# A change to a kernel

A Trainium2 kernel in raw Bass. Each change is traced through the code before it is run; then its result is given, and at the end why.

## The inputs

From the reference program:

~~~python
D_MODEL = 1024
BATCH = 1
SEQ = 256
DEPTH = 2
CHUNK = 64
D_CONV = D_MODEL // 4
CONV_WIDTH = 31
SB_HEAD_DIM = 64
D_SB = D_MODEL // 2
N_SB_HEADS = D_SB // SB_HEAD_DIM
RET_HEAD_DIM = 64
D_RET = D_MODEL // 4
N_RET_HEADS = D_RET // RET_HEAD_DIM
D_MIX = D_CONV + D_SB + D_RET
D_IN_PROJ = 2 * D_CONV + 3 * D_SB + 4 * D_RET
D_FF = ((8 * D_MODEL // 3 + 127) // 128) * 128
Q_BLOCK = 128
ROPE_BASE = 10000.0
EPS = 1e-6
GRID_W = 64
CTX_LEN = 256
N_HEADS = 8
Q_LORA = 384
KV_LORA = 256
QK_NOPE = 64
QK_ROPE = 32
V_HEAD = 64
ATTN_SCALE = (QK_NOPE + QK_ROPE) ** -0.5
HY_WIDTH = 512
HY_EMB = 17
HY_FILTER_HIDDEN = 64
HY_DECAY_MIN = -math.log(1e-2) / 1.5
HY_DECAY_MAX = -math.log(1e-2) / 0.3
D_FF_2 = 2816
N_EXPERTS = 8
TOP_K = 2
N_DENSE = (DEPTH + 1) // 2
N_MOE = DEPTH // 2
KV_START = Q_LORA
HY_START = KV_START + KV_LORA + QK_ROPE
GATE_START = HY_START + 3 * HY_WIDTH
IN_COLS = GATE_START + 2 * D_MODEL
_drawn_inputs = setup_inputs
def setup_inputs(seed=0):
    out = dict(first_inputs(seed))
    for name, value in second_inputs(seed + 1).items():
        if name != "x":
            out[name + "_2"] = value
    return out
def setup_inputs(seed=0):
    import zlib
    import numpy as np
    out = dict(_drawn_inputs(seed))
    spreads = {}
    factors = {'ffn1_norm': 2.791,
     'conv_ln_g': 4.416,
     'conv_ln_b': 5.982,
     'ret_norm_g': 5.092,
     'ffn2_norm': 4.08,
     'ctx_2': 3.856,
     'norm1_g_2': 3.638,
     'norm2_g_2': 4.852,
     'q_norm_g_2': 8.0,
     'kv_norm_g_2': 8.0,
     'w_uk_2': 2.801,
     'hy_short_b_2': 4.221,
     'hy_b1_2': 8.0,
     'hy_b2_2': 5.566,
     'hy_freq_2': 8.0,
     'hy_decay_2': 4.145,
     'final_g_2': 2.843}
    for name, (base, spread) in spreads.items():
        noise = np.random.default_rng([zlib.crc32(name.encode()), seed]).standard_normal(out[name].shape)
        drawn = base * np.exp(spread * noise) if base else spread * noise
        out[name] = __import__('jax').numpy.asarray(drawn.astype(out[name].dtype))
    for name, factor in factors.items():
        out[name] = (out[name] * factor).astype(out[name].dtype)
    return out
~~~

## The kernel

This version passes the check below. Parts that the changes do not touch are left out, as marked.

~~~python
from contextlib import ExitStack
import math
import concourse.bass as bass
from concourse import mybir
import numpy as np
F32 = mybir.dt.float32
F32R = mybir.dt.float32r
ALU = mybir.AluOpType
ACT = mybir.ActivationFunctionType
AX = mybir.AxisListType
T = 256
D = 1024
KT = D // 128
FF = 2816
NF = FF // 128
HALF = T // 2
EPS = 1e-6
CONV_W = 31
IN2 = 4256
HY0 = 672
GATE0 = 2208
NE = 8
ITEMS = 2 * NE
# ... lines 24 to 30 stand in the diff
TWO_PI_HI = 6.28125
TWO_PI_LO = 2 * math.pi - TWO_PI_HI
PI_BELOW = 3.1415925
PER = {
    ("pe", "items"): {"act_to_pe": 3, "dve_to_pe": 16},
    ("act", "items"): {"pe_to_act": 9, "dve_to_act": 1},
# ... lines 37 to 46 left out
AT = {x: i for i, x in enumerate(FFN)}
GROUP = 512
GROUPS = [min(GROUP, FF - c) for c in range(0, FF, GROUP)]
# ... lines 50 to 82 left out
def program(nc, A, out):
    with ExitStack() as ctx:
# ... lines 85 to 89 left out
        raw = sb("raw", [128, RAW, 1024])
        wlo = nc.alloc_sbuf_tensor_at("wlo", [128, RAW, 1024], F32R, offset=raw_at)
        whi = sb("whi", [128, SPLIT, 1024], F32R)
        S = sb("scratch", [128, 6144])
        X = sb("X", [128, KT, T])
        C = sb("C", [128, KT, T])
# ... lines 96 to 101 left out
        G = nc.alloc_sbuf_tensor_at("gscratch", [128, 2 * KT * T], F32, offset=g_at)
        m_at = nc.sbuf_base
        M = sb("M", [128, 42 * 256])
# ... lines 105 to 134 left out
        rows = S[:, 0:640].rearrange("p (a b) -> p a b", b=128)
# ... lines 136 to 138 left out
        MOD = sb("MOD", [128, 2, 48, 2])
# ... lines 140 to 145 left out
        def m(a, n):
            return M[:, a * 256:(a + n) * 256].rearrange("p (n t) -> p n t", t=T)
        CA, CB = m(0, 2), m(2, 2)
        QK1 = m(4, 8)
        V1 = M[:, 12 * 256:16 * 256].rearrange("p (a n) -> p a n", a=2)
        QKR = m(16, 4)
        VR = M[:, 20 * 256:22 * 256].rearrange("p (a n) -> p a n", a=2)
        GR = m(22, 2)
        rcos = M[:, 24 * 256:25 * 256]
        rsin = M[:, 25 * 256:26 * 256]
        DR = M[:, 26 * 256:32 * 256].rearrange("p (h n) -> p h n", h=4)
        VP = M[:, 32 * 256:32 * 256 + 2 * 288].rearrange("p (i n) -> p i n", i=2)
# ... lines 158 to 160 left out
        KTt = M[0:96, 18 * 256:34 * 256].rearrange("p (h n) -> p h n", h=8)
        V2 = M[:, 34 * 256:42 * 256].rearrange("p (a n) -> p a n", a=4)
        kept = nc.dram_tensor("kept", (128, 5 * 512), F32).ap()
        ACC = ctx.enter_context(nc.psum_tensor("ACC", [128, KT, T], F32))
        W = ctx.enter_context(nc.psum_tensor("W", [128, 4, 512], F32))
# ... lines 166 to 171 left out
        landed = [sem(f"landed{s}") for s in range(RAW)]
# ... lines 173 to 183 left out
        mod_landed = [sem(f"mod_landed{s}") for s in range(MODS)]
        mod_used, rows_ready, rows_turned = (sem(n) for n in ("mod_used", "rows_ready", "rows_turned"))
        proj_out, conv_step = sem("proj_out"), sem("conv_step")
        z_ready, z_taken, soft, cum_in, cum_ready, cum_taken, w_ready, y_ready, y_high, y_split = (
            sem(n) for n in ("z_ready", "z_taken", "soft", "cum_in", "cum_ready", "cum_taken", "w_ready", "y_ready",
# ... lines 189 to 197 left out
        def ffn_units(wg, wu, u0, wd):
            us = []
            for kind, f in FFN:
                if kind == "down":
                    us.append((wd[f * 128:(f + 1) * 128, :].rearrange("p (k n) -> p k n", k=KT), KT, 128))
                else:
                    us.append(cols(wg if kind == "gate" else wu, (u0 if kind == "up" else 0) + f * 128, 128))
            return us
# ... lines 206 to 222 left out
        def in2_units(l, full):
            w = A["w_in_2"][l]
            at = ([0, 128, 256] if full else []) + KV_UNITS + ([HY0 + 128 * i for i in range(12)] if full else [])
            return [cols(w, a, 128) for a in at]
        def qkv_units(l, full):
            us = [cols(A["w_uq_2"][l], h * 96, 96, 3) for h in range(8)] if full else []
            us += [cols(A["w_uk_2"][l], j * 128, 128, 2) for j in range(4)]
            return us + [cols(A["w_uv_2"][l], j * 128, 128, 2) for j in range(4)]
        def merge_units(l):
            us = []
            for n in range(KT):
                us += [cols(A["w_in_2"][l], GATE0 + n * 128, 128), cols(A["w_in_2"][l], GATE0 + D + n * 128, 128),
                       cols(A["w_br_attn_2"][l], n * 128, 128, 4), cols(A["w_br_hy_2"][l], n * 128, 128, 4)]
            return us
        def in1_units(l):
            w = A["mix_w_in"][l]
            at = [128 * n for n in range(4)]
            for half in range(2):
                at += [512 + 256 * half, 640 + 256 * half, 1024 + 256 * half, 1152 + 256 * half]
            at += [2048 + 128 * n for n in range(4)]
            us = [cols(w, a, 128) for a in at]
            us += [cols(w[512 * a:512 * a + 512], 2560, 256, 4) for a in range(2)]
            us += [cols(w, 2816 + 128 * n, 128) for n in range(2)]
            return us + [cols(w[256 * a:256 * a + 256], 1536, 512, 2) for a in range(4)]
        def out1_units(l):
            w = A["mix_w_out"][l]
# ... lines 249 to 254 left out
        PHASES1 = (("ffn1", FFU), ("in", IN1), ("out", KT), ("ffn2", FFU))
        MIXES = (("c0", 0, True), ("x0", 0, True), ("c1", 1, False), ("x1", 1, True))
# ... lines 257 to 262 left out
        for inst, l, full in MIXES:
            phases = [("ffx", FFU), ("ffc", FFU)] if inst == "c1" else []
            phases += [(inst + "in", 18 if full else 3), (inst + "qkv", 16 if full else 8)]
            phases += [(inst + "merge", 32), (inst + "out", KT)] if full else []
# ... lines 267 to 271 left out
        SUMS = {x: 3 * i for i, x in enumerate((("ffn1", 0), ("out", 0), ("ffn2", 0), ("ffn1", 1), ("out", 1),
                                                      ("ffn2", 1), "ffx", "ffc"))}
        def bank(h):
            return W[:, h, :] if h < 4 else ACC[:, 2 * (h - 4):2 * (h - 4) + 2, :].rearrange("p a t -> p (a t)")
        SZ, SE = (S[:, i * 3072:(i + 1) * 3072].rearrange("p (h n) -> p h n", h=8) for i in range(2))
        ACC4 = ACC[:, :, :].rearrange("p (b x) t -> p b (x t)", x=2)
        YT = W[:, :, :].rearrange("p b (x t) -> p (b x) t", x=2)
        RT = TT[:, :, :].rearrange("p (a j) t -> p a j t", a=2)
# ... lines 280 to 287 stand in the diff
        KF = S[:, 2816:5376].rearrange("p (f n) -> p f n", f=5)
        w1s, w2s, zs = S[0:17, 5376:5440], S[0:64, 5440:5504], S[0:17, 5504:5760]
        fq, b1c, b2c = (S[0:64, c:c + 1] for c in (5760, 5761, 5762))
        negt = S[:, 5763:5765]
        HH = G[:, 0:2048].rearrange("p (a s n) -> p a s n", a=2, s=2)
        u_s, k_s, s_s = (G[0:64, c:c + 256] for c in (0, 256, 512))
        DECAY = G[:, 2048:3072]
        HSUM = G[:, 2048:3072].rearrange("p (a n) -> p a n", a=2)
        w3 = G[0:64, 3072:4096]
        ENV = TT[:, :, :].rearrange("p (a s x) t -> p a s (x t)", a=2, s=2)
        ZT = G[:, 0:1024].rearrange("p (a n) -> p a n", a=2)
        TMP = G[:, 1024:2048].rearrange("p (a n) -> p a n", a=2)
        YF = G[:, 2048:4096].rearrange("p (f n) -> p f n", f=4)
        P2 = S[:, 2816:3840].rearrange("p (a n) -> p a n", a=2)
        PT2 = S[:, 3840:4864].rearrange("p (a n) -> p a n", a=2)
        ROT = S[:, 4864:5376].rearrange("p (a t) -> p a t", a=2)
        QROT = S[:, 2816:4864].rearrange("p (a b t) -> p a b t", a=4, b=2)
# ... lines 305 to 313 left out
        for inst, l, full in MIXES:
# ... lines 315 to 323 left out
        CONSTS = ((tri[:, :], "k_tri"), (blk[:, :], "k_blk"), (perm64[:, :], "k_perm64"),
                  (perm96[:, :], "k_perm96"), (selk[:, :, :], "k_selk"), (mask[:, :], "k_mask"), (mcos[:, :], "k_mcos"),
                  (msin[:, :], "k_msin"), (M[:, 24 * 256:26 * 256], "k_ret"), (M[:, 26 * 256:32 * 256], "k_decay"),
# ... lines 327 to 333 left out
        for l in range(2):
            at = 0
            for k in ("ffn1_norm", "mix_norm", "ffn2_norm", "conv_b", "conv_ln_g", "conv_ln_b", "ret_norm_g"):
                at = row(l, at, vec(A[k][l]))
            at = row(l, at, A["conv_w"][l].rearrange("w (a b) -> (w a) b", b=128))
            assert at == 94
            row(2, 48 * l, vec(A["b_mod_2"][l]))
        at = 0
        for k in ("norm1_g_2", "norm2_g_2", "q_norm_g_2", "kv_norm_g_2", "hy_short_b_2", "hy_bias_2"):
            for l in range(2):
                at = row(3, at, vec(A[k][l]))
        for k in (A["final_norm"], A["final_g_2"], A["c_2"][0], A["c_ctx_2"]):
# ... lines 346 to 348 left out
        for l in range(2):
            at = row(4, at, A["hy_short_w_2"][l].rearrange("w (a b) -> (w a) b", b=128))
# ... lines 351 to 354 left out
        def _(sp):
            def load(g, unit, i=None):
                src, kt, nn = unit
                item = 0 if i is None else i * FFU
                if g >= RAW:
                    sp.wait_ge(weight_used, g - RAW + 1 + item)
                s = g % RAW
                sp.dma_start(raw[:, s, 0:kt * nn].rearrange("p (k n) -> p k n", k=kt), src).then_inc(landed[s], 16)
            def stream(name, units, then={}):
                assert sizes[name] == len(units), name
                for n, unit in enumerate(units):
                    load(start[name] + n, unit)
                    if n in then:
                        mods(*then[n])
# ... lines 369 to 379 stand in the diff
                             A[name][0].rearrange("(a p) d -> p a d", p=128)).then_inc(vectors_in, 16)
            for dst, src in vectors[:HALF_V]:
# ... lines 382 to 412 stand in the diff
                e = sp.value_load(plan[0:1, bass.ds(q + 16, 1)], min_val=0, max_val=NE - 1)
                return item_units(*(lay(A[k].rearrange("o e k n -> (o e) k n"), e)
                                    for k in ("moe_w_gate_2", "moe_w_up_2", "moe_w_down_2")))
            units = expert(0)
            for n in range(RAW):
                load(MOE + n, units[n])
            n_items = sp.value_load(plan[0:1, 40:41], min_val=1, max_val=ITEMS)
            with sp.Fori(0, n_items) as i:
                units = expert(i)
                for n in range(RAW, FFU):
                    load(MOE + n, units[n], i)
                units = expert(i + 1)
                for n in range(RAW):
                    load(MOE + FFU + n, units[n], i)
        NT = 10
        @block.gpsimd
        def _(pool):
# ... lines 430 to 432 left out
            for dst, name in CONSTS:
                const(dst, A[name])
            const(rt[:, :, :], A["moe_router_2"][0].rearrange("(k p) e -> p k e", p=128))
            for inst, l, full in MIXES:
                if full:
                    pool.wait_ge(dve_to_pool, heard.next("dve_to_pool"))
                    if inst == "x0":
                        pool.dma_start(S[:, 0:2816], A["k_dft"]).then_inc(table_in, 16)
                        pool.wait_ge(dve_to_pool, heard.next("dve_to_pool"))
                        pool.wait_ge(kept_out, 16)
                        pool.dma_start(S[:, 2816:5376], kept).then_inc(kept_in, 16)
                        continue
                    for dst, src in ((S[:, 0:2816], A["k_dft"]), (w3, A["hy_w3_2"][l]),
                                     (DECAY, A["hy_decay_2"][l].rearrange("a b -> (a b)").partition_broadcast(128)),
                                     (w1s, A["hy_w1_2"][l]), (w2s, A["hy_w2_2"][l]), (zs, A["k_hyz"]), (negt, A["k_negt"]),
                                     (fq, A["hy_freq_2"][l].rearrange("(a b) -> a b", b=1)),
                                     (b1c, A["hy_b1_2"][l].rearrange("(a b) -> a b", b=1)),
                                     (b2c, A["hy_b2_2"][l].rearrange("(a b) -> a b", b=1))):
                        pool.dma_start(dst, src).then_inc(table_in, 16)
                    if inst == "c0":
                        pool.wait_ge(act_to_pool, heard.next("act_to_pool"))
                        pool.dma_start(kept, S[:, 2816:5376]).then_inc(kept_out, 16)
            for a in range(2):
                pool.wait_ge(act_to_pool, heard.next("act_to_pool"))
                pool.dma_start(out[0, a * 128:(a + 1) * 128, :], S[:, a * 1024:(a + 1) * 1024]).then_inc(stored, 16)
            pool.wait_ge(stored, 32)
        @block.tensor
        def _(pe):
# ... lines 461 to 464 left out
            def mm3(o, wh, wl, xh, xl, start, stop, swap=False):
                for i, (a, b) in enumerate(((wh, xh), (wh, xl), (wl, xh))):
# ... lines 467 to 470 left out
            def linear(p, units, x, to, token_major=(), by_tile=False, group=None):
                N = len(units)
                for n, (kt, nn) in enumerate(units):
                    if group is not None and n == 2:
                        turn_rows(group, ACC4[:, 0, :])
# ... lines 476 to 478 left out
                    wh, wl = whi[:, (p + n) % SPLIT, :], wlo[:, (p + n) % RAW, :]
# ... lines 480 to 493 left out
                    if not squared:
                        pe.wait_ge(act_to_pe, heard.next("act_to_pe"))
                    last = f32(o, ones[:, :], TT[:, k, :], k == 0, k == kt - 1)
                last.then_inc(pe_to_act, 1)
            def modulate(group, k0, k1, o):
# ... lines 499 to 505 stand in the diff
                    last.then_inc(mod_used, 2)
            def turn_rows(group, o):
                pe.wait_ge(rows_ready, group + 1)
                for n in range(4):
                    w = slice(n * 128, (n + 1) * 128)
                    last = nc.tensor.transpose(o[:, w], MR[:, w], ident[:, :])
                last.then_inc(rows_turned, 1)
            def ffn(name, group=None):
                p = start[name]
                for n, (kind, f) in enumerate(FFN):
                    if group is not None and n == 3:
                        turn_rows(group, W[:, 3, :])
                    pe.wait_ge(weight_split, p + n + 1)
                    wh, wl = whi[:, (p + n) % SPLIT, :], wlo[:, (p + n) % RAW, :]
                    if kind == "down":
                        pe.wait_ge(dve_to_pe, heard.next("dve_to_pe"))
                        for d in range(KT):
                            w = slice(d * 128, (d + 1) * 128)
                            last = mm3(ACC[:, d, :], wh[:, w], wl[:, w], hhi[:, f % 2, :], hlo[:, f % 2, :],
                                       f == 0 and d % 2 == 0, f == NF - 1)
                            if f == NF - 1 and d in (1, 3, 5):
                                last.then_inc(sum_ready, 1)
                    else:
                        o = W[:, f % 3, 0:T] if kind == "gate" else W[:, f % 3, T:2 * T]
                        for k in range(KT):
                            if n == 0:
                                pe.wait_ge(dve_to_pe, heard.next("dve_to_pe"))
                            last = mm3(o, wh[:, k * 128:(k + 1) * 128], wl[:, k * 128:(k + 1) * 128],
                                       Hhi[:, k, :], Hlo[:, k, :], k == 0, k == KT - 1)
                    last.then_inc(weight_used, 1)
            def mix1(l):
                p, outs = start["in", l], OUTS * l
                def split(n):
                    pe.wait_ge(weight_split, p + n + 1)
                    return whi[:, (p + n) % SPLIT, :], wlo[:, (p + n) % RAW, :]
# ... lines 541 to 559 left out
                def scores(i):
# ... lines 561 to 563 left out
                    for b in range(4):
                        h = 4 * i + b
                        q, k = QK1[side(h), h // 2, :], QK1[side(h), 4 + h // 2, :]
                        f32(ACC4[:, b, 0:256], k[:, 0:128], q, True, False)
                        mm(ACC4[:, b, 0:128], identR[:, :], negR[:, :], start=False, stop=True, skip_group_check=True)
                        f32(ACC4[:, b, 256:384], k[:, 128:256], q[:, 128:256], True, False)
                        last = mm(ACC4[:, b, 256:384], identR[:, :], negR[:, :], start=False, stop=True,
                                  skip_group_check=True)
                    last.then_inc(z_ready, 1)
                def sums(i):
# ... lines 574 to 577 left out
                    for b in range(4):
                        h = 4 * i + b
                        f32(ACC4[:, b, 0:256], tri[:, :], SE[:, h, 0:256], True, False)
                        f32(ACC4[:, b, 128:256], ones[:, :], SE[:, h, 256:384], False, True)
                        last = f32(ACC4[:, b, 256:384], tri[:, :], SE[:, h, 256:384])
                    last.then_inc(cum_ready, 1)
                def values(i):
# ... lines 585 to 590 left out
                    last.then_inc(y_ready, 1)
# ... lines 592 to 597 left out
                def ret_scores():
                    pe.wait_ge(cum_taken, 2 * l + 2)
                    for h in range(4):
                        q, k = QKR[side(h), h // 2, :], QKR[side(h), 2 + h // 2, :]
                        f32(ACC4[:, h, 0:256], k[:, 0:128], q)
                        last = f32(ACC4[:, h, 256:384], k[:, 128:256], q[:, 128:256])
# ... lines 604 to 610 left out
                        last = f32(W[side(h), 2, at + 128:at + T], VR[:, 1, v], DS[:, h, 256:384], False, True)
                    last.then_inc(ret_out, 1)
                def mean(o2, o, ret_in, conv_in):
                    f32(o2, blk[:, :], ret_in.rearrange("p a t -> p (a t)"))
                    for i in range(2):
                        last = f32(o, ones[:, :], conv_in[:, i, :], i == 0, i == 1)
# ... lines 617 to 623 stand in the diff
                    column(n)
                scores(1)
                column(13)
                sums(0)
                column(14)
                column(15)
# ... lines 630 to 653 left out
                for n, k in enumerate(OUT_ORDER):
# ... lines 655 to 726 left out
                pe.wait_ge(dve_to_pe, heard.next("dve_to_pe"))
                for c in range(4):
                    for f in range(4):
                        last = f32(W[:, c, 0:T], YF[:, f, c * 128:(c + 1) * 128], ginv[:, f, :], f == 0, f == 3)
                last.then_inc(pe_to_dve, 1)
            def mix2(inst, full):
# ... lines 733 to 739 stand in the diff
                for kt in ([3] if full else []) + [2]:
                    norm(kt)
                for _ in range(5 if full else 2):
                    pe.wait_ge(dve_to_pe, heard.next("dve_to_pe"))
                linear(start[inst + "qkv"], QKV(full),
                       lambda n: (Ghi, Glo) if full and n < 8 else (Ghi[:, 3:5, :], Glo[:, 3:5, :]),
# ... lines 746 to 754 left out
                hyena(inst == "x0")
                pe.wait_ge(dve_to_pe, heard.next("dve_to_pe"))
                linear(start[inst + "merge"], MERGE,
# ... lines 758 to 779 left out
            def item(i):
                pe.wait_ge(act_to_pe, heard.next("act_to_pe"))
                for n, (kind, g, j) in enumerate(ITEM):
# ... lines 783 to 789 left out
                    wh, wl = whi[:, (MOE + n) % SPLIT, :], wlo[:, (MOE + n) % RAW, :]
# ... lines 791 to 831 left out
            for k in range(KT):
                for a in range(2):
                    src = TOKENS + a * D + k * 128
                    last = nc.tensor.transpose(ACC[:, k, a * 128:(a + 1) * 128], S[:, src:src + 128], ident[:, :])
            last.then_inc(pe_to_act, 1)
            for t, n in enumerate((94, 94, 96, 106, 72)):
                last = nc.tensor.transpose(W[:, t // 4, t % 4 * 128:t % 4 * 128 + n], rows[0:n, t, :], ident[0:n, 0:n])
            last.then_inc(pe_to_dve, 1)
            pe.wait_ge(dve_to_pe, heard.next("dve_to_pe"))
            for k in range(KT):
                for a in range(2):
                    src = TOKENS + 2048 + a * D + k * 128
                    last = nc.tensor.transpose(W[:, k // 2, k % 2 * T + a * 128:k % 2 * T + a * 128 + 128],
                                               S[:, src:src + 128], ident[:, :])
# ... lines 846 to 868 stand in the diff
                pe.wait_ge(dve_to_pe, heard.next("dve_to_pe"))
            for a in range(2):
                for k in range(KT):
                    for i, h in enumerate((Hhi, Hlo)):
                        last = f32(W[:, 0, a * NE:(a + 1) * NE], h[:, k, a * 128:(a + 1) * 128].bitcast(F32), rt[:, k, :],
                                   k == 0 and i == 0, k == KT - 1 and i == 1)
            last.then_inc(pe_to_dve, 1)
            pe.wait_ge(dve_to_pe, heard.next("dve_to_pe"))
            for i, h in enumerate((Hhi, Hlo)):
# ... lines 878 to 917 left out
        def _(act):
# ... lines 919 to 927 left out
            def upto(n, end=MOE):
                while done[0] < min(n, end):
                    g = done[0]
                    act.wait_ge(landed[g % RAW], 16 * (g // RAW + 1))
                    if g >= SPLIT:
                        act.wait_ge(weight_used, g - SPLIT + 1)
                    A_(whi[:, g % SPLIT, 0:LONG[g]], raw[:, g % RAW, 0:LONG[g]], ACT.Copy).then_inc(weight_high, 1)
                    done[0] += 1
            def linear(p, units, to, evac):
                for n in range(len(units)):
# ... lines 938 to 941 left out
            def norm(src, kt=KT, shift=None, dst=None, at=0, after="one", ahead=None, o=W[:, 0, 0:T]):
                if after == "one":
                    act.wait_ge(dve_to_act, heard.next("dve_to_act"))
                for k in range(kt if after != "squared" else 0):
                    if after == "tiles":
# ... lines 947 to 957 left out
            def rows_out(group, o):
                act.wait_ge(mod_used, 16 * group + 16)
                A_(MR[:, :], o, ACT.Copy).then_inc(rows_ready, 1)
            def ffn(p):
                N, at = FFU, AT
                def high(f):
                    act.wait_ge(dve_to_act, heard.next("dve_to_act"))
                    if f >= 2:
                        act.wait_ge(weight_used, p + at[("down", f - 2)] + 1)
                    A_(hhi[:, f % 2, 0:T], hd[:, f % 3, 0:T], ACT.Copy).then_inc(act_to_dve, 1)
                upto(p + SPLIT)
                for f in range(NF):
                    n = at[("up", f)]
                    act.wait_ge(weight_used, p + n + 1)
                    A_(sg[:, f % 2, 0:T], W[:, f % 3, 0:T], ACT.Silu).then_inc(act_to_dve, 1)
                    upto(p + n + SPLIT - 1)
                    if f >= 1:
                        high(f - 1)
                    upto(p + n + SPLIT + 1)
                high(NF - 1)
                upto(p + N + AHEAD - 1)
            def mix1(l):
# ... lines 980 to 991 left out
                def take(i):
                    four = slice(4 * i, 4 * i + 4)
                    act.wait_ge(z_ready, 2 * l + i + 1)
                    A_(SZ[:, four, :], ACC4[:, :, 0:384], ACT.Copy, scale=0.125)
                    A_(SE[:, four, :], ACC4[:, :, 0:384], ACT.Abs, scale=0.125).then_inc(z_taken, 1)
# ... lines 997 to 1005 left out
                for n in range(IN1):
# ... lines 1007 to 1014 left out
                    if n not in (16, 20, 21, 22):
# ... lines 1016 to 1018 left out
                        elif n == 23:
# ... lines 1020 to 1031 left out
                for i in range(2):
                    act.wait_ge(y_ready, 2 * l + i + 1)
# ... lines 1034 to 1042 left out
            def out_and_square(p, res):
                def evac(n, b):
                    act.wait_ge(dve_to_act, heard.next("dve_to_act"))
                    return A_(TT[:, n, :], res[:, n, :], ACT.Square)
# ... lines 1047 to 1070 left out
            def hyena(inst):
                if inst != "x0":
                    hyena_filter()
                act.wait_ge(pe_to_act, heard.next("pe_to_act"))
                if inst != "x0":
# ... lines 1076 to 1079 left out
                if inst == "c0":
                    tell("act_to_pool")
                    act.wait_ge(kept_out, 16)
            def mix2(inst, full, l):
                x = inst[0] == "x"
                st = 0 if x else 1
# ... lines 1086 to 1092 stand in the diff
                tell("act_done")
                act.wait_ge(act_done, heard.next("act_done"))
                if full:
                    norm(PQ, 3, dst=Ghi, after="self")
                norm(PQ[:, 3:5, :], 2, dst=Ghi, at=3, after="one" if full else "self")
                def evac_qkv(n, b):
# ... lines 1099 to 1118 left out
                p = start[inst + "merge"]
# ... lines 1120 to 1128 left out
                out_and_square(start[inst + "out"], X if x else C)
# ... lines 1130 to 1135 left out
            def item(i):
                at = {x: n for n, x in enumerate(ITEM)}
                done = [AHEAD]
                def upto(n):
                    while done[0] < n:
                        g = MOE + done[0]
                        act.wait_ge(landed[g % RAW], 16 * (g // RAW + 1) + i * (16 * (FFU // RAW)))
                        act.wait_ge(weight_used, g - SPLIT + 1 + i * FFU)
                        A_(whi[:, g % SPLIT, :], raw[:, g % RAW, :], ACT.Copy).then_inc(weight_high, 1)
# ... lines 1145 to 1175 left out
            for b in range(4):
                A_(X[:, 2 * b:2 * b + 2, :], ACC[:, 2 * b:2 * b + 2, :], ACT.Copy)
# ... lines 1178 to 1180 left out
            act.wait_ge(pe_to_act, heard.next("pe_to_act"))
            for b in range(4):
                A_(C[:, 2 * b:2 * b + 2, :], W[:, b, :].rearrange("p (k t) -> p k t", k=2), ACT.Copy)
            tell("act_to_pe")
            tell("act_done")
            act.wait_ge(act_done, heard.next("act_done"))
# ... lines 1187 to 1199 stand in the diff
                if inst == "c1":
# ... lines 1201 to 1206 stand in the diff
            act.wait_ge(dve_to_act, heard.next("dve_to_act"))
            A_(route[:, 1, 0:16], route[:, 1, 0:16], ACT.Exp).then_inc(act_to_dve, 1)
            for o, dst in ((W, TOKhi), (ACC, TOKlo)):
                act.wait_ge(pe_to_act, heard.next("pe_to_act"))
                for b in range(4):
                    A_(dst[:, b // 2, b % 2 * 512:b % 2 * 512 + 512],
# ... lines 1213 to 1224 left out
            for n in range(AHEAD, RAW):
                act.wait_ge(landed[(MOE + n) % RAW], 16 * ((MOE + n) // RAW + 1) + n_items * (16 * (FFU // RAW)))
            split_rows()
            norm(X)
            for a in range(2):
                act.wait_ge(pe_to_act, heard.next("pe_to_act"))
                for b in range(2):
                    A_(S[:, a * 1024 + b * 512:a * 1024 + b * 512 + 512], W[:, 2 * a + b, :], ACT.Copy)
                tell("act_to_pool")
        @block.vector
        def _(dve):
# ... lines 1236 to 1247 left out
            def upto(n, end=MOE):
                while done[0] < min(n, end):
                    g = done[0]
                    dve.wait_ge(weight_high, g + 1)
                    V.tensor_tensor(wlo[:, g % RAW, 0:LONG[g]], raw[:, g % RAW, 0:LONG[g]],
                                    whi[:, g % SPLIT, 0:LONG[g]].bitcast(F32), ALU.subtract).then_inc(weight_split, 1)
                    done[0] += 1
            def linear(p, units, to, evac, extra=None):
                for n in range(len(units)):
# ... lines 1257 to 1284 left out
            def take_rows(group, o):
                l, g = group // 3, group % 3
                dve.wait_ge(rows_turned, group + 1)
                got = o.rearrange("p (n j x) -> p j n x", n=4, j=4)[:, :, :, 0:2]
                bias = PV[:, 2, 48 * l + 16 * g:48 * l + 16 * g + 16].rearrange("p (j n) -> p j n", j=4)
                link(V.tensor_tensor(MOD[:, l, 16 * g:16 * g + 16, :].rearrange("p (j n) i -> p j n i", j=4), got,
                                     bias.unsqueeze(3).broadcast_to([128, 4, 4, 2]), ALU.add))
            def hidden(p, group):
# ... lines 1293 to 1298 left out
                for f in range(NF):
# ... lines 1300 to 1307 left out
                    if group is not None and f == 1:
                        take_rows(group, W[:, 3, :])
# ... lines 1310 to 1316 left out
            def ffn(name, gate, res, group=None, tiles=True):
                hidden(start[name], group)
                for n in range(KT):
                    summed(name, n)
                    ins = V.scalar_tensor_tensor(res[:, n, :], ACC[:, n, :], gate(n), res[:, n, :], ALU.mult, ALU.add)
                    if tiles:
                        ins.then_inc(dve_to_act, 1)
# ... lines 1324 to 1330 left out
            def mix1(l):
# ... lines 1332 to 1347 left out
                def logits(i):
                    four = slice(4 * i, 4 * i + 4)
                    dve.wait_ge(cum_ready, 2 * l + i + 1)
                    V.tensor_tensor(SZ[:, four, :], SZ[:, four, :], ACC4[:, :, 0:384], ALU.subtract).then_inc(cum_taken, 1)
                def rotate_all():
                    cos, sin = (v.unsqueeze(1).broadcast_to([128, 4, T]) for v in (rcos, rsin))
                    dve.wait_ge(rot_ready, l + 1)
                    V.tensor_tensor(RT[:, 0, :, :], QKR[:, :, :], cos, ALU.mult)
                    link(V.tensor_tensor(RT[:, 1, :, :], ACC[:, 0:4, :], sin, ALU.mult))
                    V.tensor_tensor(QKR[:, :, :], RT[:, 0, :, :], RT[:, 1, :, :], ALU.add).then_inc(rot_done, 1)
# ... lines 1358 to 1364 stand in the diff
                    if n == 12:
                        softplus(0)
                    if n == 15:
                        logits(0)
                    if n == 16:
                        softplus(1)
# ... lines 1371 to 1377 left out
                    if n == 21:
                        dve.wait_ge(ret_ready, l + 1)
                        V.tensor_tensor(DS[:, :, :], ACC4[:, :, 0:384], DR[:, :, :], ALU.mult).then_inc(ret_decayed, 1)
# ... lines 1381 to 1405 left out
                for n in range(KT):
                    summed(("out", l), n)
                    V.tensor_tensor(X[:, n, :], X[:, n, :], YT[:, n, :], ALU.add).then_inc(dve_to_act, 1)
            def attention(KN, OA):
                for i in range(18):
                    c = i % 2 * 4
                    if i < 16:
                        dve.wait_ge(pe_to_dve, heard.next("pe_to_dve"))
                        link(V.tensor_reduce(small[:, c + 2:c + 3], W[:, i % 2, 0:KN], AX.X, ALU.max))
# ... lines 1415 to 1488 left out
            def mix2(inst, full, l):
                x = inst[0] == "x"
                st = 0 if x else 1
                t0 = T if x else 0
                res = X if x else C
                norm(res, lambda k: GS[:, l, st, 0, k:k + 1], shift=lambda k: MOD[:, l, k, st:st + 1], hi=Hhi, lo=Hlo)
                def evac_in(n, b):
                    i = n - 6
                    w = lambda j: PV[:, 4, 36 * l + 12 * j + i:36 * l + 12 * j + i + 1]
                    bias = PV[:, 3, 42 + 12 * l + i:43 + 12 * l + i]
                    link(V.tensor_scalar(U[:, i, :], b[:, 0:T], w(1), bias, ALU.mult, ALU.add))
                    link(V.scalar_tensor_tensor(U[:, i, 1:T], b[:, 0:T - 1], w(0), U[:, i, 1:T], ALU.mult, ALU.add))
                    V.scalar_tensor_tensor(U[:, i, 0:T - 1], b[:, 1:T], w(2), U[:, i, 0:T - 1], ALU.mult, ALU.add
# ... lines 1502 to 1508 stand in the diff
                    V.tensor_tensor(U[:, 0:4, :], U[:, 0:4, :], U[:, 4:8, :], ALU.mult)
                dve.wait_ge(pe_to_dve, heard.next("pe_to_dve"))
                if x:
                    link(V.tensor_tensor(ROT[64:96, 0, :], W[64:96, 1, 0:T], mcos[64:96, :], ALU.mult))
                    link(V.tensor_tensor(ROT[64:96, 1, :], W[64:96, 2, 0:T], msin[64:96, :], ALU.mult))
# ... lines 1514 to 1532 left out
                hyena(l, inst == "x0")
# ... lines 1534 to 1547 left out
                linear(start[inst + "merge"], MERGE, to_merge, evac_merge)
                tell("dve_to_act")
                split_lo(TT, 0, Hhi, Hlo, 0, 8).then_inc(dve_to_pe, 1)
                def evac_out(n, b):
                    V.scalar_tensor_tensor(res[:, n, :], b[:, 0:T], MOD[:, l, 16 + n, st:st + 1], res[:, n, :],
# ... lines 1553 to 1565 left out
            def add_tiles(r):
                dve.wait_ge(pe_to_dve, heard.next("pe_to_dve"))
                for d in range(4 * r, 4 * r + 4):
                    ins = V.scalar_tensor_tensor(X[:, d, :], ACC[:, 4 + d % 4, :], MOD[:, 1, 40 + d, 0:1], X[:, d, :],
                                                 ALU.mult, ALU.add)
                return ins
            def item(i):
                at = {x: n for n, x in enumerate(ITEM)}
                done = [AHEAD]
                def upto(n):
                    while done[0] < n:
                        g = MOE + done[0]
                        dve.wait_ge(weight_high, g + 1 + i * FFU)
                        V.tensor_tensor(wlo[:, g % RAW, :], raw[:, g % RAW, :], whi[:, g % SPLIT, :].bitcast(F32), ALU.subtract
# ... lines 1580 to 1621 left out
            V.tensor_copy(PV[:, 2, 0:96], W[:, 0, 256:352])
            V.tensor_copy(PV[:, 3, 0:106], W[:, 0, 384:490])
            V.tensor_copy(PV[:, 4, 0:72], W[:, 1, 0:72])
            tell("dve_to_pe")
            tell("dve_to_act")
            settle()
# ... lines 1628 to 1638 stand in the diff
                        V.scalar_tensor_tensor(GS[:, l, st, w, :], MOD[:, l, 8 + 24 * w:16 + 24 * w, st], 1.0,
                                               PV[:, 3, 16 * w + 8 * l:16 * w + 8 * l + 8], ALU.add, ALU.mult)
                settle()
            norm(X, lambda k: PV[:, 3, 74 + k:75 + k], to=X, told=True, ahead=start["c0in"] + AHEAD)
            scales(0)
            for inst, l, full in MIXES:
                if inst == "c1":
                    scales(1)
# ... lines 1647 to 1653 stand in the diff
            dve.wait_ge(pe_to_dve, heard.next("pe_to_dve"))
            L = route[:, 0, 0:16].rearrange("p (a e) -> p a e", a=2)
            EL = route[:, 1, 0:16].rearrange("p (a e) -> p a e", a=2)
            more = route[:, 2, 0:128].rearrange("p (a e f) -> p a e f", a=2, e=NE)
            same = route[:, 3, 0:128].rearrange("p (a e f) -> p a e f", a=2, e=NE)
            rank = route[:, 4, 0:16].rearrange("p (a e) -> p a e", a=2)
            link(V.tensor_copy(L, W[:, 0, 0:16].rearrange("p (a e) -> p a e", a=2)))
            tell("dve_to_pe")
            V.tensor_reduce(small[:, 0:2], L, AX.X, ALU.max)
# ... lines 1663 to 1671 left out
            link(V.tensor_reduce(rank, more, AX.X, ALU.add))
# ... lines 1673 to 1675 left out
            link(V.tensor_reduce(small[:, 2:4], EL, AX.X, ALU.add))
# ... lines 1677 to 1694 left out
            link(V.tensor_reduce(before, m1, AX.X, ALU.add))
            link(V.tensor_tensor(m1, square(kplan[:, 256:512]), before.unsqueeze(1).broadcast_to([128, 16, 16]), ALU.is_equal))
            link(V.tensor_tensor(m1, m1, active.unsqueeze(1).broadcast_to([128, 16, 16]), ALU.mult))
            for n in range(2):
                link(V.tensor_tensor(m2, m1, kplan[:, 512 + 16 * n:528 + 16 * n].unsqueeze(1).broadcast_to([128, 16, 16]),
                                     ALU.mult))
                link(V.tensor_reduce(row, m2, AX.X, ALU.add))
                link(V.tensor_copy(plan[:, 16 * n:16 * n + 16], row))
            link(V.tensor_reduce(row[:, 0:1], active, AX.X, ALU.add))
# ... lines 1704 to 1723 left out
            norm(X, lambda k: PV[:, 3, 82 + k:83 + k])
            tell("dve_to_pe")
def tables():
# ... lines 1727 to 1754 left out
    full = np.exp(log_gamma[:, None, None] * np.abs(t[None, None, :] - s)) * (s // 64 <= t[None, :] // 64) * 0.125
# ... lines 1756 to 1765 left out
    tiles = lambda v: v.reshape(-1, 128, v.shape[1]).transpose(1, 0, 2).reshape(128, -1)
    dft = np.concatenate([tiles(c), tiles(snn), tiles(sn), tiles(cn), tiles(np.concatenate([gc, gs]))], axis=1)
# ... lines 1768 to 1778 left out
def kernel(**inputs):
# ... lines 1780 to 1782 left out
    arrays, A = {}, {}
    for name, a in [*inputs.items(), *tables().items()]:
        a = np.ascontiguousarray(a)
        arrays[f"in_{name}"] = a
        A[name] = nc.dram_tensor(f"in_{name}", a.shape, mybir.dt.from_np(a.dtype), kind="ExternalInput").ap()
    out = nc.dram_tensor("out_0", (1, T, D), F32, kind="ExternalOutput").ap()
    nc.disable_value_cache = True
    program(nc, A, out)
    r = run_bass_kernel_spmd(nc, [arrays], core_ids=[0])
    return r.results[0]["out_0"]
~~~

## The check

Each version is built for the chip and then run in the instruction-level simulator with its race detector on. The run must end, and the outputs must be finite and agree with the reference within bounds. A version can fail by a data race, a semaphore race, a deadlock, NaN or inf, wrong values, a read of memory that it has not written, or a refusal by the build. The simulator fills memory that was never written with NaN and refuses most reads of bytes that still belong to an earlier tile. The race detector takes semaphore waits and drains, with what follows from them, as order. Queue order serves between TensorE's matmuls and transposes, except in the row-tile case below; on another engine it does not order a compute instruction's write after an earlier compute instruction's read, whatever the distance. It also counts as data races, when nothing orders them, two engines on one PSUM bank and 32-partition quadrant, reads included; two matmuls from different row tiles of one tiling mode into one bank and quadrant; and two Pool instructions in which different Q7 cores both read or both write the same 16 partitions, the cores being counted from each operand's start partition. A wait on an engine's compute instruction covers its earlier compute instructions. Most reads of SBUF or PSUM bytes last written under another tensor's name are refused, padding included.

## Change 1, to the kernel above

~~~diff
--- before.py
+++ after.py
@@ -24,7 +24,7 @@
 RAW = 11
 SPLIT = 6
 FFU = 3 * NF
-MODS = 9
+MODS = 13
 SCALE = (64 + 32) ** -0.5
 TOP_K = 2
 ROUND = 1.5 * 2.0 ** 23
@@ -280,8 +280,14 @@
         DS = SE[:, 0:4, :]
         side = lambda h: slice(h % 2 * 64, h % 2 * 64 + 64)
         def mod_slot(u):
-            s = u % MODS
-            return S[:, s * 1024:(s + 1) * 1024] if s < 6 else M[:, 2048 + (s - 6) * 1024:2048 + (s - 5) * 1024]
+            s = u % 16 % MODS
+            if s < 6:
+                return S[:, s * 1024:(s + 1) * 1024]
+            if s < 9:
+                return M[:, 2048 + (s - 6) * 1024:2048 + (s - 5) * 1024]
+            return G[:, (s - 9) * 1024:(s - 8) * 1024]
+        def mod_loads(u):
+            return u // 16 * (2 if u % 16 % MODS < 16 - MODS else 1) + u % 16 // MODS + 1
         fc, fsn, fs0 = (S[:, i * 512:(i + 1) * 512].rearrange("p (a f) -> p a f", a=2) for i in range(3))
         fcn = S[:, 1536:1792].rearrange("p (a f) -> p a f", a=2)
         ginv = S[:, 1792:2816].rearrange("p (f t) -> p f t", f=4)
@@ -369,11 +375,13 @@
             def mods(group, first, last):
                 for u in range(16 * group + first, 16 * group + last):
                     l, g, k, c = group // 3, group % 3, u % 16 // 2, u % 2
-                    if u >= MODS:
-                        sp.wait_ge(mod_used, u - MODS + 1)
+                    if u % 16 >= MODS:
+                        sp.wait_ge(mod_used, 16 * group + (u % 16 - MODS) // 2 * 2 + 2)
+                    elif group:
+                        sp.wait_ge(mod_used, 16 * group)
                     at = g * 2048 + c * 1024
                     sp.dma_start(mod_slot(u), A["w_mod_2"][l][k * 128:(k + 1) * 128, at:at + 1024]
-                                 ).then_inc(mod_landed[u % MODS], 16)
+                                 ).then_inc(mod_landed[u % 16 % MODS], 16)
             sp.dma_start(ident[:, :], A["k_ident"]).then_inc(vectors_in, 16)
             for i, name in enumerate(("x", "ctx_2")):
                 sp.dma_start(S[:, TOKENS + i * 2048:TOKENS + (i + 1) * 2048].rearrange("p (a d) -> p a d", a=2),
@@ -382,31 +390,21 @@
                 sp.dma_start(dst, src).then_inc(vectors_in, 16)
             for l in range(2):
                 w1, w2 = A["ffn1_w_in"][l], A["ffn1_w_out"][l]
-                then = {24: (3 * l, 0, MODS)}
-                if l == 1:
-                    then[RAW - 1] = (2, MODS, 16)
-                stream(("ffn1", l), ffn_units(w1, w1, FF, w2), then)
-                stream(("in", l), in1_units(l), {RAW - 1: (3 * l, MODS, 16)})
+                stream(("ffn1", l), ffn_units(w1, w1, FF, w2),
+                       {RAW - 1: (1, MODS, 16), 24: (2, 0, MODS)} if l else {24: (0, 0, MODS)})
+                stream(("in", l), in1_units(l), {RAW - 1: (2 * l, MODS, 16)})
                 stream(("out", l), out1_units(l))
                 w1, w2 = A["ffn2_w_in"][l], A["ffn2_w_out"][l]
-                units = ffn_units(w1, w1, FF, w2)
-                for n, unit in enumerate(units):
-                    load(start["ffn2", l] + n, unit)
-                    if n == 2:
-                        sp.wait_ge(y_ready, 2 * l + 2)
-                        mods(3 * l + 1, 0, MODS)
-                    if n == RAW - 1:
-                        mods(3 * l + 1, MODS, 16)
-                    if n == 24:
-                        mods(3 * l + 2, 0, MODS)
+                stream(("ffn2", l), ffn_units(w1, w1, FF, w2), {24: (2 * l + 1, 0, MODS)})
             for inst, l, full in MIXES:
                 if inst == "c1":
-                    for nm in ("ffx", "ffc"):
-                        stream(nm, ffn_units(A["ffn_w_gate_2"][0], A["ffn_w_up_2"][0], 0, A["ffn_w_down_2"][0]))
-                stream(inst + "in", in2_units(l, full), {RAW - 1: (5, MODS, 16)} if inst == "c0" else {})
+                    units = ffn_units(A["ffn_w_gate_2"][0], A["ffn_w_up_2"][0], 0, A["ffn_w_down_2"][0])
+                    stream("ffx", units, {4: (4, 6, MODS), RAW - 1: (4, MODS, 16), 24: (5, 0, MODS)})
+                    stream("ffc", units, {RAW - 1: (5, MODS, 16)})
+                stream(inst + "in", in2_units(l, full), {RAW - 1: (3, MODS, 16)} if inst == "c0" else {})
                 stream(inst + "qkv", qkv_units(l, full))
                 if full:
-                    stream(inst + "merge", merge_units(l))
+                    stream(inst + "merge", merge_units(l), {12: (4, 0, 6)} if inst == "x0" else {})
                     stream(inst + "out", [cols(A["w_out_2"][l], n * 128, 128) for n in range(KT)])
             sp.wait_ge(plan_ready, 1)
             def expert(q):
@@ -499,7 +497,7 @@
                 for k in range(k0, k1):
                     for c in range(2):
                         u = 16 * group + 2 * k + c
-                        pe.wait_ge(mod_landed[u % MODS], 16 * (u // MODS + 1))
+                        pe.wait_ge(mod_landed[u % 16 % MODS], 16 * mod_loads(u))
                     for j in range(4):
                         w = mod_slot(16 * group + 2 * k + j // 2)[:, j % 2 * 512:j % 2 * 512 + 512]
                         last = f32(o[32 * j:32 * j + 32, :], CS[:, k, :], w, k == 0, k == KT - 1)
@@ -617,7 +615,7 @@
                     return last
                 for n in range(9):
                     if n == 2:
-                        turn_rows(3 * l, ACC4[:, 0, :])
+                        turn_rows(2 * l, ACC4[:, 0, :])
                     column(n)
                 scores(0)
                 for n in range(9, 13):
@@ -733,7 +731,7 @@
                 x = inst[0] == "x"
                 norm()
                 linear(start[inst + "in"], IN2(full), lambda n: (Hhi, Hlo), to_in2(full), by_tile=True,
-                       group=5 if inst == "c0" else None)
+                       group=3 if inst == "c0" else None)
                 for i in range(2 if x else 1):
                     last = f32(W[0:96, 1 + i, 0:T], selk[:, i, :], PQ[:, 5, :])
                 last.then_inc(pe_to_dve, 1)
@@ -846,23 +844,28 @@
             last.then_inc(pe_to_act, 1)
             pe.wait_ge(act_to_pe, heard.next("act_to_pe"))
             for l in range(2):
+                if l == 1:
+                    modulate(1, 0, 2, W[:, 3, :])
                 norm()
                 if l == 1:
-                    modulate(2, 0, KT, W[:, 3, :])
-                ffn(("ffn1", l), 2 if l else None)
+                    modulate(1, 2, KT, W[:, 3, :])
+                ffn(("ffn1", l), 1 if l else None)
+                modulate(2 * l, 0, 2, W[:, 3, :])
                 norm()
-                modulate(3 * l, 0, KT, W[:, 3, :])
+                modulate(2 * l, 2, KT, W[:, 3, :])
                 mix1(l)
                 norm(o=ACC[:, 0, :])
-                modulate(3 * l + 1, 0, KT, ACC4[:, 2, :])
-                ffn(("ffn2", l), 3 * l + 1)
+                ffn(("ffn2", l))
+            modulate(3, 0, 2, W[:, 3, :])
             norm()
-            modulate(5, 0, KT, W[:, 3, :])
+            modulate(3, 2, KT, W[:, 3, :])
             for inst, l, full in MIXES:
                 if inst == "c1":
-                    for name in ("ffx", "ffc"):
+                    for name, group in (("ffx", 4), ("ffc", 5)):
+                        modulate(group, 0, 2, W[:, 3, :])
                         norm(squared=name == "ffx")
-                        ffn(name)
+                        modulate(group, 2, KT, W[:, 3, :])
+                        ffn(name, group)
                 mix2(inst, full)
             norm(squared=True)
             for _ in range(KT):
@@ -1086,7 +1089,7 @@
                 t0 = T if x else 0
                 norm(X if x else C, shift=lambda k: MOD[:, l, k, st:st + 1], dst=Hhi)
                 if inst == "c0":
-                    rows_out(5, W[:, 3, :])
+                    rows_out(3, W[:, 3, :])
                 def evac_in(n, b):
                     return A_(PQ[:, n if full else n + 3, :], b[:, 0:T], ACT.Copy)
                 linear(start[inst + "in"], IN2(full), to_in2(full), evac_in)
@@ -1187,13 +1190,12 @@
             for l in range(2):
                 norm(X, dst=Hhi, after="tiles" if l else "one", ahead=start["ffn1", l] + AHEAD)
                 if l == 1:
-                    rows_out(2, W[:, 3, :])
+                    rows_out(1, W[:, 3, :])
                 ffn(start["ffn1", l])
                 norm(X, dst=Hhi, after="tiles", ahead=start["in", l] + AHEAD)
-                rows_out(3 * l, W[:, 3, :])
+                rows_out(2 * l, W[:, 3, :])
                 mix1(l)
                 norm(X, dst=Hhi, after="tiles", ahead=start["ffn2", l] + AHEAD, o=ACC[:, 0, :])
-                rows_out(3 * l + 1, ACC4[:, 2, :])
                 ffn(start["ffn2", l])
             norm(X, after="tiles", ahead=start["c0in"] + AHEAD)
             for inst, l, full in MIXES:
@@ -1201,6 +1203,7 @@
                     for name, st, src in (("ffx", 0, X), ("ffc", 1, C)):
                         norm(src, shift=lambda k: MOD[:, 0, 24 + k, st:st + 1], dst=Hhi,
                              after="one" if st else "squared")
+                        rows_out(4 + st, W[:, 3, :])
                         ffn(start[name])
                 mix2(inst, full, l)
             norm(X, shift=lambda k: MOD[:, 1, 24 + k, 0:1], dst=Hhi, after="squared")
@@ -1358,7 +1361,7 @@
                 for n in range(IN1):
                     upto(p + n + 1 + LEAD)
                     if n == 3:
-                        take_rows(3 * l, ACC4[:, 0, :])
+                        take_rows(2 * l, ACC4[:, 0, :])
                     if n == 4:
                         dve.wait_ge(proj_out, OUTS * l + 4)
                         link(V.tensor_tensor(VP[:, :, 30:30 + T], CA[:, :, :], CB[:, :, :], ALU.mult))
@@ -1502,7 +1505,7 @@
                                            ).then_inc(dve_to_pe, 1)
                 def extra(n):
                     if n == 3:
-                        take_rows(5, ACC4[:, 0, :])
+                        take_rows(3, ACC4[:, 0, :])
                 linear(start[inst + "in"], IN2(full), to_in2(full), evac_in, extra if inst == "c0" else None)
                 settle()
                 if full:
@@ -1628,11 +1631,11 @@
             for l in range(2):
                 V.tensor_copy(PL[:, 0:94], PV[:, l, 0:94])
                 norm(X, lambda k: PL[:, k:k + 1], hi=Hhi, lo=Hlo, told=l == 1, ahead=start["ffn1", l] + AHEAD)
-                ffn(("ffn1", l), lambda n: 0.5, X, 2 if l else None)
+                ffn(("ffn1", l), lambda n: 0.5, X, 1 if l else None)
                 norm(X, lambda k: PL[:, 8 + k:9 + k], hi=Hhi, lo=Hlo, told=True, ahead=start["in", l] + AHEAD)
                 mix1(l)
                 norm(X, lambda k: PL[:, 16 + k:17 + k], hi=Hhi, lo=Hlo, told=True, ahead=start["ffn2", l] + AHEAD)
-                ffn(("ffn2", l), lambda n: 0.5, X, 3 * l + 1)
+                ffn(("ffn2", l), lambda n: 0.5, X)
             def scales(l):
                 for st in range(2):
                     for w in range(2):
@@ -1647,7 +1650,7 @@
                     for name, st, res in (("ffx", 0, X), ("ffc", 1, C)):
                         norm(res, lambda k: GS[:, 0, st, 1, k:k + 1], shift=lambda k: MOD[:, 0, 24 + k, st:st + 1],
                              hi=Hhi, lo=Hlo, told=st == 0)
-                        ffn(name, lambda n: MOD[:, 0, 40 + n, st:st + 1], res, tiles=False)
+                        ffn(name, lambda n: MOD[:, 0, 40 + n, st:st + 1], res, 4 + st, tiles=False)
                         settle()
                 mix2(inst, full, l)
             norm(X, lambda k: GS[:, 1, 0, 1, k:k + 1], shift=lambda k: MOD[:, 1, 24 + k, 0:1], hi=Hhi, lo=Hlo, told=True)
~~~

### Trace

1. The diff in order.
- `MODS` goes from 9 to 13.
- `mod_slot` puts slots 0-5 in `S`, 6-8 in `M` and 9-12 in `G`, and the slot index restarts for each group. `mod_loads` is new.
- SP's `mods` has new `mod_used` thresholds and indexes `mod_landed` per group.
- The load schedule moves: group 0 in ffn1/in of layer 0, 1 in ffn2 of layer 0 and ffn1 of layer 1, 2 in ffn1/in of layer 1, 3 in ffn2 of layer 1 and c0in, 4 in x0merge/ffx, 5 in ffx/ffc.
- PE waits with `mod_loads`. `turn_rows` and `modulate` change group numbers, with k = 0, 1 issued before the norm and k = 2..7 after it.
- ACT `rows_out` and DVE `take_rows` follow: in uses `2*l`, ffn1 of layer 1 uses 1, c0in uses 3, ffx/ffc use `4 + st`.
- `("ffn2", l)` no longer takes a group, and the SP wait on `y_ready` disappears.

2. Do the slots fit? Slot 5 ends at `S` column 6144, its full width. Slot 8 ends at `M` column 5120 of 10752. Slot 12 is `G[:, 3072:4096]`, and `gscratch` is 2*8*256 = 4096 wide. All are F32 SBUF, legal for DMA and for the matmul's moving operand. This closes.

3. Do the landed counts match? Each group loads units 0..12 into slots 0..12 and 13..15 into slots 0..2. For u = 0, `mod_loads` is 1; for u = 13 (slot 0) it is 0+1+1 = 2. For u = 16 it is 2+0+1 = 3, the third load of slot 0. For u = 28 (slot 12) it is 1+0+1 = 2, its second load. For group 5, u = 95 is slot 2: 5*2+1+1 = 12, its last load. Waits are in multiples of 16 and need the full increment. Two loads on one semaphore are separated by `mod_used`, whose PE increment follows PE's wait on the earlier landing. This closes.

4. Are slots reused early? u%16 = 13 and 14 wait for 16*group+2, after k = 0 has used slots 0 and 1. u%16 = 15 waits for +4, after k = 1 has used slots 2 and 3. Later groups' first 13 units wait for `16 * group`, so the previous group is fully consumed. This is exact.

5. Can SP block in a circle? For group 0, slots 0..12 are requested after ffn1 unit 24. At unit RAW-1 = 10 of in, `load` needs weight_used up to the start of that phase, so PE has finished ffn1. SP then needs mod_used 2 for u = 13. `modulate(0, 0, 2, ...)` needs only units 0..3 and stands before the norm. PE reaches k = 6 later and finds units 13..15 requested. Group 1 does the same across ffn2 and ffn1, group 3 across ffn2 and c0in, and group 5 across ffx and ffc. Group 4 has units 0..5 from merge unit 12, 6..12 from ffx unit 4, and 13..15 after `modulate(4, 0, 2, ...)`. No circle is visible.

6. May slots 0-5 overwrite `S` during x0merge? Load 12 needs weight_used at merge+2, and PE starts merge only after `hyena` and `pe.wait_ge(dve_to_pe, ...)`. PE's table reads therefore precede. The merge evacuation lines are left out, so any later `S` use there cannot be traced. The `M` and `G` slots at ffx unit 4 need weight_used at ffx+4-10, six short of the end of the out phase, when two of its eight units are used and merge is over. The printed lines show no conflict.

7. Does the early `modulate` overwrite `W[:, 3, :]` while it is read? After ffn1 of layer 1, DVE took the rows at f = 1, and each later down unit waits on `dve_to_pe`; ordered. After ffn2, PE wrote only banks 0-2 of `W`; bank 3's earlier `YT` reads precede the tile signals heard in the norm. Group 5 follows ffx in the same way. Before ffx, the preceding writer is x0's out `linear`. Its bank choice and waits are left out, so a bank race there is neither shown nor excluded.

8. Do the row handoffs keep order? `rows_out` waits for mod_used 16*group+16. `turn_rows` waits for rows_ready group+1, and `take_rows` for rows_turned group+1. The groups come in order 0,1,2,3,4,5 on all three engines. In ffx, ACT evacuates before its FFN loop, PE turns at n = 3 and DVE takes at f = 1. The counts agree.

9. Is each piece of `MOD` written before its reader? `take_rows` sets `l, g = group // 3, group % 3` and writes `MOD[:, l, 16 * g:16 * g + 16, :]`. Groups 0, 1, 2 fill layer 0 before `scales(0)`. Group 3, in c0in, fills `MOD[:, 1, 0:16]`. Group 4 fills 16:32 within ffx. Group 5 fills 32:48 only at f = 1 of ffc.

10. Who reads layer 1? `scales(1)` runs immediately after `if inst == "c1":`, before the `for name, st, res in (("ffx"...` loop. Its body loops w over 0 and 1 and reads `MOD[:, l, 8 + 24 * w:16 + 24 * w, st]`. For w = 0 that is 8:16, written by group 3. For w = 1 it is 32:40, which belongs to group 5.

11. Can semaphores make the DVE write come first? No: both are on DVE, and `scales(1)` stands earlier in its program than `take_rows(5, ...)` in ffc. DVE cannot reach the write before that read. The old code took group 5 in c0in, before this point. No printed line initialises `MOD[:, 1, 32:40]`, and the declaration `sb("MOD", ...)` does not write it. Those 8 columns are unwritten at the read for both st values, on every schedule.

12. Is the result used? `GS[:, 1, 0, 1, k:k + 1]` scales the norm before the router and is not recomputed after ffc. The never-written values would reach routing and the output.

13. Weighing: slot sizes, counts and reuse close. The bank 3 access before ffx is only a possibility behind left-out lines. The read of `MOD[:, 1, 32:40]` in `scales(1)` before group 5's rows is certain. The forecast is a failure on memory never written, with NaN as what that memory would yield.

Verdict before the run: it reads memory that it has not written, or goes out of bounds (chance of passing: 4 in 100).

### Result

The version read memory that it had not written, or went out of bounds.

~~~text
RuntimeError: Attempt to read data for sbuf tensor MOD (id: 52) accessed memory that's uninitialized
~~~

## Trying a fix

Steps 10 and 11 already found this fault. The uninitialised tensor `MOD` in the message is read by `scales(1)`, columns 32:40 of layer 1, before group 5 fills them in ffc. The repair must place that call after ffc's `take_rows` and before c1's `mix2` reads `GS`.

~~~diff
--- before.py
+++ after.py
@@ -1647,5 +1647,4 @@
             for inst, l, full in MIXES:
                 if inst == "c1":
-                    scales(1)
                     for name, st, res in (("ffx", 0, X), ("ffc", 1, C)):
                         norm(res, lambda k: GS[:, 0, st, 1, k:k + 1], shift=lambda k: MOD[:, 0, 24 + k, st:st + 1],
@@ -1653,4 +1652,5 @@
                         ffn(name, lambda n: MOD[:, 0, 40 + n, st:st + 1], res, 4 + st, tiles=False)
                         settle()
+                    scales(1)
                 mix2(inst, full, l)
             norm(X, lambda k: GS[:, 1, 0, 1, k:k + 1], shift=lambda k: MOD[:, 1, 24 + k, 0:1], hi=Hhi, lo=Hlo, told=True)
~~~

With groups 3, 4 and 5 all taken, `scales(1)` reads only written columns. The two inner norms use `GS[:, 0, ...]`, so the later call starves nobody, and no cross-engine count changes. What remains is a hidden second fault: `modulate(4, 0, 2, W[:, 3, :])` runs before the norm, perhaps while bank 3 from the out phase of x0 is still being evacuated, or slots 0-5 meet a left-out use of `S` in merge. A pass is more likely than not. Chance of passing: 71 in 100.

The patched version passed the check.

The run confirms that moving `scales(1)` behind the ffx/ffc loop clears the read and that the rest passes the simulator's check; the patched version was not run on a chip. The patch cures the fault and adds no wait. It keeps the whole load schedule and gives up only the early place of `scales(1)`. The forecast's doubts about bank 3 and `S` in merge rested on left-out lines, and no race was reported there.

## Why change 1 failed

The deciding rule comes from the check: memory never written must as a rule not be read. Before the change, `take_rows(5, ACC4[:, 0, :])` ran in c0in, ahead of c1, and protected the early call.

By the code a chip would be harmed as well (not run): `GS[:, 1, 0, 1, :]` would be computed from whatever bytes lay there, is not recomputed, and scales the norm before the router.

The trace in hindsight. The verdict before the run was right. Steps 9 to 11 decided it, and they hold. Recounting confirms the 12 loads of slot 2 by u = 95, the `mod_used` offsets of +2 and +4, and the two out units used when ffx unit 4 loads.

Step 6 on `S` during merge and step 7 on bank 3 before ffx rested on left-out lines. The patched version keeps those loads and the early `modulate`, so its pass settles both doubts, and the circular-wait question of step 5, for the simulator.

To carry over. When a producer is moved later to spread its loads, list every reader of its destination, loop-computed slices included, and check that each still stands after the new write in program order. Correct semaphore counts for the moved group say nothing about a reader that precedes it on the same engine.
